# A change to a kernel

A Trainium2 kernel in raw Bass. Each change is traced through the code before it is run; then its result is given, and at the end why.

## The inputs

From the reference program:

~~~python
D_MODEL = 1024
BATCH = 1
SEQ = 512
DEPTH = 2
CHUNK = 64
CONV_W = 4
BR_W = 512
N_BRANCH = 3
DN_HEADS = 4
DN_DK = 128
DN_DV = 128
LRU_W = BR_W
LRU_BLOCKS = 8
LRU_BLK = LRU_W // LRU_BLOCKS
LRU_C = 8.0
LA_HEADS = 8
LA_HD = 64
LA_PAST = 8
LA_BAND = (LA_PAST + 1) * CHUNK
REL_CLIP = 128
MEM_LEN = 256
XA_HEADS = 4
XA_HD = D_MODEL // XA_HEADS
D_FF = 2816
ALPHA = (2 * DEPTH) ** 0.25
BETA = (8 * DEPTH) ** -0.25
LN_EPS = 1e-5
NORM_EPS = 1e-6
NEG_INF = -1e30
SPLITS = (DN_HEADS * DN_DK, DN_HEADS * DN_DK, DN_HEADS * DN_DV, DN_HEADS * DN_DV,
          DN_HEADS, DN_HEADS, LRU_W, LRU_W, LA_HEADS * LA_HD, LA_HEADS * LA_HD,
          LA_HEADS * LA_HD, N_BRANCH * D_MODEL)
N_IN = sum(SPLITS)
kernel_name = "hybrid_deltanet_rglru_chunkattn_deepnorm"
~~~

The reference program's inputs, by name, type and shape:

~~~text
x: float32 [1, 512, 1024]
mem: float32 [1, 256, 1024]
ln_g: float32 [2, 4, 1024]
ln_b: float32 [2, 4, 1024]
ffn_w12: float32 [2, 2, 1024, 5632]
ffn_w3: float32 [2, 2, 2816, 1024]
mix_w_in: float32 [2, 1024, 7688]
dn_conv_w: float32 [2, 4, 1536]
dn_a_log: float32 [2, 4]
dn_dt_bias: float32 [2, 4]
dn_norm_w: float32 [2, 128]
lru_conv_w: float32 [2, 4, 512]
lru_conv_b: float32 [2, 512]
lru_gate_w: float32 [2, 2, 8, 64, 64]
lru_gate_b: float32 [2, 2, 512]
lru_lambda: float32 [2, 512]
la_rel_bias: float32 [2, 8, 257]
w_branch: float32 [2, 3, 512, 1024]
mix_w_out: float32 [2, 1024, 1024]
xa_wq: float32 [2, 1024, 1024]
xa_wkv: float32 [2, 1024, 2048]
xa_wo: float32 [2, 1024, 1024]
~~~

## The kernel

This version passes the check below. Parts that the changes do not touch are left out, as marked.

~~~python
from contextlib import ExitStack
import numpy as np
import concourse.bass as bass
from concourse import mybir
F32 = mybir.dt.float32
F32R = mybir.dt.float32r
ALU = mybir.AluOpType
ACT = mybir.ActivationFunctionType
AX = mybir.AxisListType
P = 128
DEPTH = 2
SEQ = 512
# ... lines 13 to 19 left out
HA = 8
HDA = 64
# ... lines 22 to 24 left out
HN = 4
CH = SEQ // P
REL = 128
ALPHA = (2 * DEPTH) ** 0.25
LN_EPS = 1e-5
# ... lines 30 to 35 stand in the diff
PHASES = [("ffn_up0", 2 * KF, 2 * KF), ("ffn_down0", KD, 3 * KD), ("att_qk", 2 * KB, 2 * KB),
          ("att_v", CH, CH), ("lru_x", KB, KB), ("lru_g", KB, KB), ("mixer", 16 * HN, 13 * HN), ("mix_out", KD, KD), ("x_qa", 4, 4), ("mem_k", KD, KD),
# ... lines 38 to 44 left out
def mixer_tiles():
    tiles, unit = [], 0
    def add(kind, a, b, at=0, ends=True):
# ... lines 48 to 78 left out
    return tiles
MIXER = mixer_tiles()
MIXER_A = [sum(k[0] != "up" for k in MIXER[:t + 1]) for t in range(len(MIXER))]
MIXER_D = [sum(k[0] == "up" for k in MIXER[:t + 1]) for t in range(len(MIXER))]
INDEX = {k[:3]: t for t, k in enumerate(MIXER)}
# ... lines 84 to 90 stand in the diff
FILL |= {f"q{s}": 1 for s in range(1, LEVELS - 1)} | {f"qt{LEVELS - 1}": 1}
FILL |= {f"{x}{c}": 1 for x in "vo" for c in range(CH)}
# ... lines 93 to 95 left out
def filled_before(h, step):
    at = DN_PE.index((h, step))
    return min(FILL_END, 4 * PARTS[0] + FILL_LRU + sum(parts_before(*x) for x in DN_PE[:at + 1]))
def parts_before(h, step):
    return FILL_AHEAD.get((h, step), FILL.get(step, 0) if (h, step) in CORE else 0)
# ... lines 101 to 110 left out
P_LNG, P_LNB = 0, 4 * KD
# ... lines 112 to 128 left out
C_ID, C_CAUSAL, C_FLIP, C_LEVEL = 0, P, 2 * P, 3 * P
# ... lines 130 to 156 left out
        self.sem, self.per_layer, self.start = handle, per_layer, start
# ... lines 158 to 161 left out
        self.sem, self.steps, self.next, self.start = handle, steps, 0, start
        self.place = {step: n for n, step in enumerate(steps)}
        assert len(self.place) == len(steps)
    def after(self, layer, *step):
        return layer * len(self.steps) + (self.start + self.place[step] + 1)
    def before(self, layer):
        return layer * len(self.steps) + self.start
    def done(self, ins, *step):
        assert self.steps[self.next % len(self.steps)] == step, (step, self.steps[self.next % len(self.steps)])
        self.next += 1
        return ins.then_inc(self.sem, 1)
class Chain:
    def __init__(self, eng, handle):
        self.eng, self.sem, self.n = eng, handle, 0
# ... lines 176 to 179 left out
def delta_steps(ahead, beside, core, tail, end):
    steps = [x for s in range(LEVELS) for x in beside(s, 0, -1)] + ahead(0)
    for h in range(HN):
        steps += core(h, lambda s: beside(s, h + 1, h - 1))
        steps += tail(h, ahead(h + 1))
    return steps + end(HN - 1)
# ... lines 186 to 193 stand in the diff
        steps += (only(h - 1, "o_spread") if s == LEVELS - 1 else []) + only(h, f"p{s}") + beside(s) + (only(h, f"q{s}") if s < LEVELS - 1 else []) + only(h, f"qt{s}")
    return steps
def pe_tail(h, ahead):
    return (only(h, "w") + ahead[:1] + only(h, "v0", "o0", "s0", "v1", "o1", "s1") + ahead[1:]
# ... lines 198 to 204 stand in the diff
    return only(h, "w") + only(h - 1, "y_hi") + ahead + only(h, "o", "o_sq")
def dve_ahead(h):
    return only(h + 1, "conv1" if h else "conv0")
# ... lines 208 to 216 stand in the diff
    for s in range(1, LEVELS):
        steps += only(h, f"c{s + 1}") if s < LEVELS - 1 else []
        steps += (beside(s) if s not in DVE_LATE else []) + (only(h, f"n{s}") if s < LEVELS - 1 else []) + only(h, f"t{s}")
        steps += beside(s) if s in DVE_LATE else []
    return steps
# ... lines 222 to 231 stand in the diff
                  | {4 * p + 24: ("g_gate", p, 0) for p in range(KB)})
# ... lines 233 to 241 left out
def trunk(nc, xT, memT, stream, par_d, ba_w_d, gate_w_d, table_d, const_d, ext_d, outT):
    with ExitStack() as ctx:
        def sem(name):
            return ctx.enter_context(nc.semaphore(name))
        def sb(name, shape, dt=F32, scope=ctx):
            return scope.enter_context(nc.sbuf_tensor(name, shape, dt))
# ... lines 248 to 251 left out
        wh = sb("wh", [P, SLOTS, UNIT], F32R)
# ... lines 253 to 264 stand in the diff
        stat = sb("stat", [P, 5, CH])
# ... lines 266 to 270 left out
        with ExitStack() as mix:
            ych = sb("ych", [P, 2 * KB, SEQ], F32R, mix)
            with ExitStack() as lru_w:
                gate_w = sb("gate_w", [P, 2, KB, P], F32, lru_w)
            ycl = sb("ycl", [P, 2 * KB, SEQ], F32R, mix)
# ... lines 276 to 283 stand in the diff
                aq = sb("aq", [P, KB, SEQ], F32, att)
                ak = sb("ak", [P, KB, SEQ], F32, att)
                av = sb("av", [P, CH, BRW], F32, att)
                bias = sb("bias", [P, HA, 2 * P], F32, att)
# ... lines 288 to 298 left out
            with ExitStack() as dn:
                yah = sb("yah", [P, KB, SEQ], F32R, dn)
                yal = sb("yal", [P, KB, SEQ], F32R, dn)
                with ExitStack() as heads:
                    dt_ = sb("decay", [P, CH, P], F32, heads)
                    mt = sb("mt", [P, CH, P], F32, heads)
                    qk = sb("qk", [P, CH, P], F32, heads)
                    kg = sb("kg", [P, CH, P], F32, heads)
                    kd = sb("kd", [P, CH, P], F32, heads)
                    vk = sb("vk", [P, CH, P], F32, heads)
# ... lines 309 to 313 left out
                    vn = sb("vn", [P, P], F32, heads)
# ... lines 315 to 333 left out
        ident = const[:, C_ID:C_ID + P]
# ... lines 335 to 346 left out
        consts_set, waited_apart = sem("consts_set"), sem("waited_apart")
# ... lines 348 to 378 left out
        dn_pe, dn_act, dn_dve = (StepSignal(sem(n), steps) for n, steps in (("dn_pe", DN_PE), ("dn_act", DN_ACT), ("dn_dve", DN_DVE)))
# ... lines 380 to 388 left out
        aux = ctx.enter_context(nc.psum_tensor("aux", [P, 4, SEQ], F32))
        B4, B5, B6, B7 = (aux[:, n, :] for n in range(4))
# ... lines 391 to 398 left out
        def tiles(bank):
            bank = bank[:, :]
            return bank.rearrange("p (c m) -> p c m", c=CH)
# ... lines 402 to 424 left out
        def _(pool):
            pool.dma_start(const[:, :], const_d).then_inc(const_loaded, 16)
            pool.memset(ones[:, :], 1.0).then_inc(consts_set, 1)
            pool.memset(mean_w[:, :], 1.0 / DM).then_inc(consts_set, 1)
            pool.memset(eps_rms[:, :], NORM_EPS).then_inc(consts_set, 1)
# ... lines 430 to 435 stand in the diff
                pool.tensor_scalar(wh[:, s, :], raw[:, s, :], 1.0, 0.0, ALU.mult, ALU.add).then_inc(hi_step, 1)
# ... lines 437 to 455 left out
        def _(pe):
            def mm(out, w, x, start=True, stop=True):
                return pe.matmul(out, w, x, start=start, stop=stop, skip_group_check=True)
# ... lines 459 to 485 left out
            def simple_tile(l, name, n, ready=None, cols=slice(0, SEQ), rhs=of_x, i=0):
                free_bank(l, name, i * 4 + (n - 3))
                unit_here(l, i * 4 + (UNIT0[name] + n))
                unit(acc[:, n % 4, cols], n % SLOTS, range(KD), 0, rhs, True, True, ready).then_inc(acc_ready.sem, 1)
# ... lines 490 to 628 left out
            def attention(l):
# ... lines 630 to 656 left out
                for m in range(4):
                    mm(aux[:, m, :], flip, bias[:, 2 * m:2 * m + 2, :]).then_inc(bias_flipped.sem, 1)
# ... lines 659 to 712 left out
            def rg_lru(l):
                pe.wait_ge(lru_dve.sem, lru_dve.after(l, f"conv{KB - 1}"))
                pe.wait_ge(mix_par_loaded[0], l * 16 + 16)
                for p in range(KB):
                    if p >= 2:
                        pe.wait_ge(lru_dve.sem, lru_dve.after(l, f"xi{p - 2}"))
                    for g in range(2):
                        mm(aux[:, 2 * (p % 2) + g, :], gate_w[:, g, p, :], lc[:, p, :]).then_inc(lru_gates.sem, 1)
# ... lines 721 to 760 left out
            def delta(l):
                def dve(h, step):
                    pe.wait_ge(dn_dve.sem, dn_dve.after(l, h, step))
                def act(h, step):
                    pe.wait_ge(dn_act.sem, dn_act.after(l, h, step))
# ... lines 766 to 776 stand in the diff
                    return last
                def squares_summed(p):
                    act(p, "o_sq")
                    done(columns(2, lr[:, p, :]), p, "rms_cols")
                def beside(s, n, p):
                    if s == 1 and n < HN:
                        if n:
                            dve(n - 1, "qk")
# ... lines 785 to 811 stand in the diff
                    if n:
                        act(n - 1, "w")
                    for c in range(CH):
                        tok = slice(c * P, (c + 1) * P)
                        last = mm(tiles(B4)[:, c, :], k[:, tok], k[:, tok])
                    done(last, n, "kk")
                def keys_turned(n):
                    filled(n, "k_turned")
                    dve(n, "m")
                    for c in range(CH):
                        last = pe.transpose(tiles(B4)[:, c, :], dc2[n % 2][:, 1, c * P:(c + 1) * P], ident)
# ... lines 823 to 829 stand in the diff
                    filled(h, "v_turned")
                    if h:
                        dve(h - 1, "v3")
                    dve(h, "silu2")
                    for c in range(CH):
                        last = pe.transpose(tiles(B6)[:, c, :], dc[:, 2, c * P:(c + 1) * P], ident)
                    done(last, h, "v_turned")
# ... lines 837 to 843 stand in the diff
                    done(last, h, "kq")
                    filled(h, "inv0_turned")
                    dve(h, "t0")
                    act(h, "kg")
                    dve(h, "kd")
                    for c in range(CH):
                        last = pe.transpose(tiles(B4)[:, c, :], tt[:, c, :], ident)
                    done(last, h, "inv0_turned")
# ... lines 852 to 861 stand in the diff
                        if s > 1:
                            dve(h, f"n{s - 1}")
                        for c in range(CH):
                            last = mm(tiles(B4)[:, c, :], tiles(tmp[1])[:, c, :], tiles(tmp[0])[:, c, :])
# ... lines 866 to 880 left out
                    filled(h, "w")
                    dve(h, f"t{LEVELS - 1}")
                    for c in range(CH):
# ... lines 884 to 890 stand in the diff
                        if c:
# ... lines 892 to 894 left out
                        o = B6[:, 0:P]
                        last = mm(o, tt[:, c, :], vk[:, c, :], True, c == 0)
                        if c:
# ... lines 898 to 907 stand in the diff
                            mm(o, state[:, :], dc[:, 0, c * P:(c + 1) * P], True, False)
                        done(mm(o, vn[:, :], qk[:, c, :], c == 0, True), h, f"o{c}")
                        if c < CH - 1:
                            done(mm(B7[:, 0:P], kd[:, c, :], vn[:, :]), h, f"s{c}")
                        if c == 1 and h + 1 < HN:
                            keys_turned(h + 1)
            def delta_end(l):
                fill(l, parts_before(HN - 1, "rms_cols"))
                pe.wait_ge(dn_act.sem, dn_act.after(l, HN - 1, "o_sq"))
                for c in range(CH):
# ... lines 918 to 926 stand in the diff
                fill(l, len(mixer))
                wait_apart(pe, dn_dve.sem, dn_dve.after(l, HN - 1, "y_lo"))
# ... lines 929 to 1035 left out
                    last.then_inc(acc_ready.sem, 1)
                split_tiles(l, "x_out", 2, lambda d: [(UNIT0["x_out"] + d, k, k, None) for k in range(KD)])
# ... lines 1038 to 1044 stand in the diff
                ffn(l, 0, 0)
                attention(l)
# ... lines 1047 to 1060 left out
        def _(act):
            chain = Chain(act, act_step)
            def fn(out, in_, func, **kw):
                return act.activation(out, in_, func, **kw)
            def tile_ready(l, name, n):
                act.wait_ge(acc_ready.sem, acc_ready.at(l, TILE0[name] + 1) + n)
            def ffn_inner(l, which):
                up = f"ffn_up{which}"
                with act.Fori(0, KF // 2) as i:
                    for m in range(2):
                        tile_ready(l, up, i * 4 + 2 * m)
                        act.wait_ge(freed_d.sem, freed_d.at(l, FREE_D[up] + 2 * m) + i * 4)
                        fn(tmp[0][:, :], acc[:, 2 * m, :], ACT.Tanh, scale=0.5).then_inc(silu_th.sem, 1)
                        act.wait_ge(freed_d.sem, freed_d.at(l, FREE_D[up] + 2 * m + 2) + i * 4)
                        fn(hh[:, i * 2 + m, :], tmp[2][:, :], ACT.Copy).then_inc(inner_hi.sem, 1)
# ... lines 1076 to 1091 left out
            def layer_norm(l, norm, square, loads=None):
# ... lines 1093 to 1096 left out
                def row(d, half):
# ... lines 1098 to 1100 left out
                    affine.done(fn(xf[:, d, t], xf[:, d, t], ACT.Identity, scale=par[:, P_LNG + c:P_LNG + c + 1],
                                   bias=par[:, P_LNB + c:P_LNB + c + 1]), norm, half, d)
# ... lines 1103 to 1120 left out
            def attention(l):
                for n in range(2 * KB):
                    tile_ready(l, "att_qk", n)
                    dst, scale = (aq[:, n, :], HDA ** -0.5) if n < KB else (ak[:, n - KB, :], 1.0)
                    fn(dst, acc[:, n % 4, :], ACT.Copy, scale=scale).then_inc(freed_a.sem, 1)
                    if n == KB - 1:
                        delta_rows(l)
                for t in range(CH):
                    tile_ready(l, "att_v", t)
                    fn(av[:, t, :], acc[:, t, :], ACT.Copy).then_inc(freed_a.sem, 1)
                act.wait_ge(lam_arg.sem, lam_arg.at(l, 1))
                fn(lam[:, 2, :], lam[:, 1, :], ACT.Exp, scale=-1.0).then_inc(lam_exp.sem, 1)
                act.wait_ge(cols_ready.sem, cols_ready.at(l, 1))
                fn(cols[:, 2, :, :], cols[:, 0, :, :], ACT.Exp).then_inc(cols_exp.sem, 1)
                for m in range(2):
                    act.wait_ge(bias_flipped.sem, bias_flipped.at(l, m + 3))
                    fn(bias[:, 2 * m + 4:2 * m + 6, :], aux[:, m + 2, :].rearrange("p (h k) -> p h k", h=2),
                       ACT.Copy).then_inc(bias_copied_late.sem, 1)
                def turned_copy(n):
# ... lines 1140 to 1142 left out
                    fn(pt[:, 0:i + 1, i * P:(i + 1) * P], tiles(aux[:, 2 + n % 2, :])[:, 0:i + 1, :],
                       ACT.Copy).then_inc(turned_out.sem, 1)
                def out_copy(pair):
                    act.wait_ge(att_out.sem, att_out.at(l, 2 * pair + 2))
                    fn(ych[:, KB + pair, :], acc[:, pair % 2, :], ACT.Copy).then_inc(yc_hi.sem, 1)
                for n in range(HA * CH):
# ... lines 1149 to 1151 left out
                    fn(s, s, ACT.Exp, bias=neg_max[:, n:n + 1], accum_out=row_sum[:, n:n + 1]).then_inc(exps.sem, 1)
# ... lines 1153 to 1161 left out
            def lru_beside(l, n):
                step, p = LRU_BESIDE_ACT.get(n, (None, None))
                if step == "x":
                    tile_ready(l, "lru_x", p)
                    fn(lx[:, p, :], acc[:, 2 + p % 2, :], ACT.Copy).then_inc(freed_a.sem, 1)
                elif step == "g_sq":
# ... lines 1168 to 1171 left out
                    fn(lg[:, p, :], acc[:, 2 + p % 2, :], ACT.Copy).then_inc(freed_a.sem, 1)
# ... lines 1173 to 1175 left out
            def rg_lru(l):
                def dve(step):
                    act.wait_ge(lru_dve.sem, lru_dve.after(l, step))
                def own(step):
                    act.wait_ge(lru_act.sem, lru_act.after(l, step))
# ... lines 1181 to 1201 left out
                for p in range(KB):
                    if p in LRU_DRAIN:
                        drain(l, LRU_DRAIN[p])
                    dve(f"y{p}")
                    done(fn(ych[:, p, :], tmp[p % 2][:, :], ACT.Copy), f"y_hi{p}")
            def delta_rows(l):
# ... lines 1208 to 1210 left out
                fn(rows[32:32 + HN, :], B7[32:32 + HN, :], ACT.Tanh, scale=0.5).then_inc(beta_th.sem, 1)
            def mixer_tile(l, t):
                kind, a, b = MIXER[t][:3]
                tile_ready(l, "mixer", t)
                if kind == "proj":
                    if a and b < 3:
                        act.wait_ge(dn_dve.sem, dn_dve.after(l, a - 1, f"conv{b}"))
                    elif a >= 2:
                        act.wait_ge(dn_dve.sem, dn_dve.after(l, a - 2, "z_gate"))
                    fn(dx[:, b, :] if b < 3 else dz[:, a % 2, :], acc[:, t % 4, :], ACT.Copy).then_inc(freed_a.sem, 1)
# ... lines 1221 to 1229 left out
                fn(gt[:, slot, :], acc[:, t % 4, :], ACT.Tanh, scale=0.5).then_inc(freed_a.sem, 1)
            drained = [KB]
            def drain(l, count):
                while drained[0] < len(MIXER) and PARTS_TO[drained[0]] <= count:
                    if MIXER[drained[0]][0] != "up":
                        mixer_tile(l, drained[0])
                    drained[0] += 1
            def delta(l):
                act.wait_ge(cols_exp.sem, cols_exp.at(l, 1))
                def dve(h, step):
                    act.wait_ge(dn_dve.sem, dn_dve.after(l, h, step))
                def pe_(h, step):
# ... lines 1242 to 1250 stand in the diff
                    dve(p, "y")
                    done(fn(yah[:, p, :], li[:, p, :], ACT.Copy), p, "y_hi")
                def beside(s, n, p):
                    dc, hc = dc2[n % 2], hc2[n % 2]
# ... lines 1255 to 1261 left out
                    if s == 2 and n < HN:
# ... lines 1263 to 1270 left out
                        done(fn(sq_sum[:, :], dc[:, 0, :], ACT.Tanh, scale=0.5), n, "th0")
                    if s == 3 and n < HN:
                        dve(n, "silu0")
# ... lines 1274 to 1283 stand in the diff
                        if p >= 0:
                            z_tanh(p)
                def keys_out(n):
                    pe_(n, "k_turned")
                    for c in range(CH):
                        last = fn(kg[:, c, :], tiles(B4)[:, c, :], ACT.Identity, scale=cols[:, 2, c, n:n + 1],
                                  bias=eps_0[:, :])
                    done(last, n, "kg")
                for s in range(LEVELS):
                    beside(s, 0, -1)
# ... lines 1294 to 1300 stand in the diff
                        pe_(h, f"p{s}")
                        done(fn(tmp[2][:, :], B4, ACT.Copy), h, f"p{s}")
                        beside(s, h + 1, h - 1)
                    pe_(h, "w")
# ... lines 1305 to 1308 left out
                        keys_out(h + 1)
# ... lines 1310 to 1317 stand in the diff
                def split(d):
                    act.wait_ge(merged.sem, merged.at(l, d + 1))
                    fn(mh[:, d, :], xf[:, d, :], ACT.Copy).then_inc(merged_hi.sem, 1)
                for d in range(0, KD, 2):
                    drain(l, PARTS_TO[INDEX["gate", 0, d + 1]])
# ... lines 1323 to 1330 left out
            def memory_split(l):
                act.wait_ge(mem_loaded, l * 16 + 16)
                fn(meh[:, :, :], mraw[:, :, :], ACT.Copy).then_inc(mem_hi.sem, 1)
            def cross_attention(l):
                def query_out(name, n, d, bank):
                    tile_ready(l, name, n)
                    fn(xq[:, d, :], acc[:, bank, :], ACT.Copy, scale=(DM // HX) ** -0.5).then_inc(freed_a.sem, 1)
                def high(n):
# ... lines 1339 to 1341 left out
                    fn(wh[:, n % SLOTS, :], raw[:, n % SLOTS, :], ACT.Copy).then_inc(hi_by_act, 1)
# ... lines 1343 to 1345 left out
                for n in range(KD):
# ... lines 1347 to 1349 left out
                    fn(xk[:, n, :], acc[:, n % 4, 0:MEM], ACT.Copy).then_inc(freed_a.sem, 1)
# ... lines 1351 to 1357 left out
                def out_copy(h):
                    for m in range(2):
                        act.wait_ge(x_att_out.sem, x_att_out.at(l, 2 * h + m + 1))
                        fn(oh[:, 2 * h + m, :], acc[:, 2 + m, :], ACT.Copy).then_inc(xo_hi.sem, 1)
                for n in range(HX * CH):
# ... lines 1363 to 1371 left out
                    if n == X_VALUES_OUT:
                        for t in range(4):
                            tile_ready(l, "mem_v", t)
                            fn(xv[:, t // 2, (t % 2) * SEQ:(t % 2 + 1) * SEQ], acc[:, t, :], ACT.Copy).then_inc(freed_a.sem, 1)
# ... lines 1376 to 1385 left out
            for half in range(2):
                act.wait_ge(x_loaded[half], 16)
                for k in range(KD):
                    fn(xh[:, k, tokens(half)], xf[:, k, tokens(half)], ACT.Copy).then_inc(x_hi.sem, 1)
# ... lines 1390 to 1416 left out
        def _(dve):
            chain = Chain(dve, dve_step)
            link = chain.link
            tt_, ts_, stt_ = dve.tensor_tensor, dve.tensor_scalar, dve.scalar_tensor_tensor
# ... lines 1421 to 1424 left out
            def ffn_inner(l, which):
                up = f"ffn_up{which}"
                with dve.Fori(0, KF // 2) as i:
                    for m in range(2):
                        j = i * 2 + m
                        dve.wait_ge(silu_th.sem, silu_th.at(l, which * KF + 1) + j)
                        stt_(tmp[1][:, :], tmp[0][:, :], 1.0, acc[:, 2 * m, :], ALU.add, ALU.mult).then_inc(freed_d.sem, 1)
                        dve.wait_ge(freed_d.sem, freed_d.at(l, FREE_D[up] + 2 * m + 1) + i * 4)
                        tile_ready(l, up, i * 4 + (2 * m + 1))
                        tt_(tmp[2][:, :], tmp[1][:, :], acc[:, 2 * m + 1, :], ALU.mult).then_inc(freed_d.sem, 1)
                        dve.wait_ge(inner_hi.sem, inner_hi.at(l, which * KF + 1) + j)
                        low(hl[:, j, :], tmp[2][:, :], hh[:, j, :]).then_inc(inner_lo.sem, 1)
            def out_projection(l, name, norm, factor, parts=False):
                def tile(d, half):
                    t = tokens(half)
                    if parts and half != 1:
                        tt_(xf[:, d, :], xh[:, d, :].bitcast(F32), xl[:, d, :].bitcast(F32), ALU.add).then_inc(x_whole.sem, 1)
# ... lines 1442 to 1527 left out
            def attention(l):
                dve.wait_ge(mix_par_loaded[2], l * 16 + 16)
                dve.tensor_copy(ext[:, 0:P - 1], ext[:, P - 1:P].broadcast_to([HA, P - 1])).then_inc(ext_padded.sem, 1)
# ... lines 1531 to 1533 left out
                for m in range(2):
                    dve.wait_ge(bias_flipped.sem, bias_flipped.at(l, m + 1))
                    dve.tensor_copy(bias[:, 2 * m:2 * m + 2, :], aux[:, m, :].rearrange("p (h k) -> p h k", h=2)).then_inc(bias_copied.sem, 1)
                dve.wait_ge(bias_copied.sem, bias_copied.at(l, 2))
                dve.wait_ge(bias_copied_late.sem, bias_copied_late.at(l, 2))
                dve.memset(bias[0:P // 2, :, 3 * P // 2:2 * P], NEG).then_inc(bias_masked.sem, 1)
                dve.wait_ge(bias_masked.sem, bias_masked.at(l, 1))
                def normalise(n):
# ... lines 1542 to 1544 left out
                    ts_(s, s, inv_sum[:, n:n + 1], None, ALU.mult).then_inc(probs.sem, 1)
# ... lines 1546 to 1548 left out
                for n in range(HA * CH):
# ... lines 1550 to 1558 left out
                    tt_(sc[:, i, near], bank[:, near], bias[:, h, (0 if i else P):2 * P], ALU.add).then_inc(biased.sem, 1)
# ... lines 1560 to 1582 left out
            def lru_rates(l):
                lam_p = par[:, P_LAM:P_LAM + KB]
                link(ts_(lam[:, 0, :], lam_p, -1.0, None, ALU.mult))
                tt_(lam[:, 1, :], lam[:, 0, :], lam_p, ALU.max).then_inc(lam_arg.sem, 1)
                link(ts_(lam[:, 6:8, :], par[:, P_GB:P_GB + 2 * KB].rearrange("p (g k) -> p g k", g=2), 0.5, None, ALU.mult))
            def lru_rates_out(l):
# ... lines 1589 to 1591 left out
                ts_(lam[:, 5, :], lam[:, 5, :], LRU_C / 2, None, ALU.mult).then_inc(lam_ready.sem, 1)
# ... lines 1593 to 1608 left out
            def rg_lru(l):
                def act_(step):
                    dve.wait_ge(lru_act.sem, lru_act.after(l, step))
                done = lru_dve.done
                def own(step):
                    dve.wait_ge(lru_dve.sem, lru_dve.after(l, step))
# ... lines 1615 to 1635 left out
            def delta_rows(l):
# ... lines 1637 to 1641 left out
                tt_(tmp[0][r, :], tmp[0][r, :], row_f, ALU.max).then_inc(row_arg.sem, 1)
# ... lines 1643 to 1651 left out
                ts_(rows[b, :], rows[b, :], 0.5, 0.5, ALU.mult, ALU.add).then_inc(rows_ready.sem, 1)
                dve.wait_ge(rows_turned.sem, rows_turned.at(l, 1))
                link(dve.tensor_copy(cols[:, 1, :, :], tiles(B6)[:, :, 32:32 + HN]))
                dve.tensor_copy(cols[:, 0, :, :], tiles(B6)[:, :, 0:HN]).then_inc(cols_ready.sem, 1)
            drained = [KB]
            def mixer_tile(l, t):
# ... lines 1658 to 1663 left out
                if r == 1:
                    stt_(xf[:, d, :], gate, 1.0, acc[:, t % 4, :], ALU.add, ALU.mult).then_inc(freed_d.sem, 1)
                    return
                stt_(gate, gate, 1.0, acc[:, t % 4, :], ALU.add, ALU.mult).then_inc(freed_d.sem, 1)
# ... lines 1668 to 1670 left out
                tt_(xf[:, d, :], xf[:, d, :], gate, ALU.add).then_inc((partial if r else merged).sem, 1)
            def drain(l, count):
                while drained[0] < len(MIXER) and PARTS_TO[drained[0]] <= count:
                    if MIXER[drained[0]][0] == "up":
                        mixer_tile(l, drained[0])
                    drained[0] += 1
# ... lines 1677 to 1679 left out
            def delta(l):
                def act_(h, step):
                    dve.wait_ge(dn_act.sem, dn_act.after(l, h, step))
                def pe_(h, step):
                    drain(l, filled_before(h, step))
                    dve.wait_ge(dn_pe.sem, dn_pe.after(l, h, step))
                def own(h, step):
                    dve.wait_ge(dn_dve.sem, dn_dve.after(l, h, step))
                done = dn_dve.done
                def wide(x):
                    return x.rearrange("p (a b) -> p a b", a=1).broadcast_to([P, CH, P])
                def silu_of(n, m):
# ... lines 1692 to 1700 stand in the diff
                    done(stt_(z, z, 1.0, dz[:, p % 2, :], ALU.add, ALU.mult), p, "z_gate")
                def head_out(p):
                    pe_(p, "o_spread")
# ... lines 1704 to 1710 left out
                def beside(s, n, p):
                    dc, hc = dc2[n % 2], hc2[n % 2]
# ... lines 1713 to 1724 left out
                    if s == 2 and n < HN:
                        act_(n, "decay_exp")
                        done(tt_(dt_[:, :, :], dt_[:, :, :], wide(causal), ALU.mult), n, "decay")
                        silu_of(n, 0)
# ... lines 1729 to 1742 stand in the diff
                        if p >= 0:
                            z_gated(p)
# ... lines 1745 to 1758 stand in the diff
                    done(tt_(tiles(tmp[1]), mt[:, :, :], level_mask(0), ALU.mult), n, "c0")
                def keys_last(n):
                    act_(n, "kg")
# ... lines 1762 to 1769 left out
                for h in range(HN):
                    dc, hc = dc2[h % 2], hc2[h % 2]
# ... lines 1772 to 1780 left out
                    for s in range(1, LEVELS):
# ... lines 1782 to 1786 left out
                        if s < LEVELS - 1:
                            pe_(h, f"q{s}")
                            done(tt_(tmp[0][:, :], tmp[0][:, :], B7, ALU.subtract), h, f"n{s}")
                        pe_(h, f"qt{s}")
                        done(tt_(tt[:, :, :], tt[:, :, :], tiles(B6), ALU.subtract), h, f"t{s}")
                        if s in DVE_LATE:
# ... lines 1793 to 1799 stand in the diff
                        if c == 0:
                            done(dve.tensor_copy(state[:, :], B7[:, 0:P]), h, "s0")
                        else:
                            act_(h, "last_exp")
                            done(stt_(state[:, :], state[:, :], hc[:, 0, c:c + 1], B7[:, 0:P], ALU.mult, ALU.add), h, f"s{c}")
                        if h + 1 < HN:
# ... lines 1806 to 1812 stand in the diff
            def merge(l):
# ... lines 1814 to 1816 left out
                for d in range(0, KD, 2):
# ... lines 1818 to 1820 left out
                    drain(l, PARTS_TO[INDEX["up", 0, d + 1]])
# ... lines 1822 to 1824 left out
            def cross_attention(l):
                def normalise(n):
                    dve.wait_ge(x_exps.sem, x_exps.at(l, n + 1))
                    link(dve.reciprocal(x_inv[:, n:n + 1], x_sum[:, n:n + 1]))
                    ts_(x_sc(n), x_sc(n), x_inv[:, n:n + 1], None, ALU.mult).then_inc(x_probs.sem, 1)
# ... lines 1830 to 1839 left out
                        out_low(n // CH - 1)
# ... lines 1841 to 1847 stand in the diff
                    dve.wait_ge(x_hi.sem, half * KD + k + 1)
# ... lines 1849 to 1869 left out
def pack(x, mem, ln_g, ln_b, ffn_w12, ffn_w3, mix_w_in, dn_conv_w, dn_a_log, dn_dt_bias, dn_norm_w, lru_conv_w,
# ... lines 1871 to 1886 left out
    q, kk, v, z, bb, aa, lx_, lg_, aq_, ak_, av_, gl = np.split(
# ... lines 1888 to 1954 left out
~~~

## The check

Each version is built for the chip and then run in the instruction-level simulator with its race detector on. The run must end, and the outputs must be finite and agree with the reference within bounds. A version can fail by a data race, a semaphore race, a deadlock, NaN or inf, wrong values, a read of memory that it has not written, or a refusal by the build. The simulator fills memory that was never written with NaN and refuses most reads of bytes that still belong to an earlier tile.

## Change 1, to the kernel above

~~~diff
--- before.py
+++ after.py
@@ -30,6 +30,8 @@
 NORM_EPS = 1e-6
 NEG = -1e30
 LRU_C = 8.0
+DK = 128
+Q_EPS = 4 * NORM_EPS * DK
 UNIT = 1024
 SLOTS = 4
 LEVELS = 7
@@ -84,7 +86,7 @@
 PART = 2
 FILL_LRU = 12
 LRU_DRAIN = {0: 20, 1: 24, 3: 28}
-FILL_AHEAD = {(0, "norm_cols"): 10, (0, "k_spread"): 4, (0, "q_spread"): 2, (0, "kk"): 2, (0, "k_turned"): 2,
+FILL_AHEAD = {(0, "kk"): 6, (0, "norm_cols"): 6, (0, "k_turned"): 6,
               (HN - 1, "rms_cols"): 2, (HN - 1, "o_spread"): 2}
 FILL = {"v_turned": 1, "kq": 1, "inv0_turned": 1, "w": 1}
 FILL |= {f"p{s}": 2 if 1 < s < LEVELS - 1 else 1 for s in range(1, LEVELS)}
@@ -186,8 +188,7 @@
 def only(h, *steps):
     return [(h, x) for x in steps] if 0 <= h < HN else []
 def pe_beside(s, n, p):
-    return {1: only(n, "decay_rows"), 4: only(p, "rms_cols") + only(n, "norm_cols"), 5: only(n, "k_spread"),
-            6: only(n, "q_spread")}.get(s, [])
+    return {1: only(n, "decay_rows"), 4: only(p, "rms_cols") + (only(0, "kk") if n == 0 else []) + only(n, "norm_cols")}.get(s, [])
 def pe_core(h, beside):
     steps = only(h, "v_turned", "kq", "inv0_turned")
     for s in range(1, LEVELS):
@@ -198,7 +199,7 @@
             + only(h, "v2", "o2", "s2", "v3", "o3"))
 def act_beside(s, n, p):
     return {1: only(n, "exp_g", "th1"), 2: only(n, "decay_exp", "kd_exp", "last_exp", "sq1", "th0"), 3: only(n, "sq0"),
-            4: [(n - 1, "std")] + only(n, "th2") + only(p, "z_th")}.get(s, [])
+            4: only(n, "v_scale") + only(p, "std") + only(n, "th2") + only(p, "z_th")}.get(s, [])
 def act_core(h, beside):
     return only(h, "vk", "inv0") + [x for s in range(1, LEVELS) for x in only(h, f"p{s}") + beside(s)]
 def act_tail(h, ahead):
@@ -208,9 +209,9 @@
 def dve_beside(s, n, p):
     return {1: only(n, "g_last", "decay_min", "kd_arg", "silu1") + (only(n, "conv0") if n > 1 else []),
             2: only(n, "decay", "silu0") + (only(n, "conv2") if n else []),
-            4: [(n - 1, "rate")] + (only(0, "conv2") if n == 0 else []),
-            5: only(n, "k_normed", "silu2") + (only(1, "conv1") if n == 0 else []) + only(p, "z_gate"),
-            6: only(p, "o_normed", "y") + only(n, "q_normed")}.get(s, [])
+            4: only(p, "o_arg") + only(n, "k_sum", "q_sum", "k_inv", "k_rate") + only(p, "rate") + (only(0, "conv2") if n == 0 else []),
+            5: only(n, "silu2") + (only(1, "conv1") if n == 0 else []) + only(p, "z_gate"),
+            6: only(p, "o_normed", "y")}.get(s, [])
 DVE_LATE = (1, 2, 4)
 def dve_core(h, beside):
     steps = only(h, "t0", "c1", "qk", "q_dec") + dve_ahead(h)
@@ -222,10 +223,10 @@
 def dve_tail(h, ahead):
     return (only(h, "v0", "s0") + ahead[:1] + only(h - 1, "y_lo") + only(h, "v1", "s1") + ahead[1:2] + only(h, "v2", "s2")
             + ahead[2:] + only(h, "v3"))
-DN_PE = delta_steps(lambda n: only(n, "kk", "k_turned"), pe_beside, pe_core, pe_tail, lambda p: only(p, "rms_cols", "o_spread"))
-DN_ACT = delta_steps(lambda n: only(n, "kg"), act_beside, act_core, act_tail, lambda p: [(HN, "std")] + only(p, "z_th", "y_hi"))
+DN_PE = delta_steps(lambda n: only(n, *(("kk",) if n else ()), "k_turned"), pe_beside, pe_core, pe_tail, lambda p: only(p, "rms_cols", "o_spread"))
+DN_ACT = delta_steps(lambda n: only(n, "kg"), act_beside, act_core, act_tail, lambda p: only(p, "std", "z_th", "y_hi"))
 DN_DVE = only(0, "conv1", "conv0") + delta_steps(lambda n: only(n, "m", "c0", "kd"), dve_beside, dve_core, dve_tail,
-                     lambda p: [(HN, "rate")] + only(p, "z_gate", "o_normed", "y", "y_lo"))
+                     lambda p: only(p, "o_arg", "rate", "z_gate", "o_normed", "y", "y_lo"))
 CORE = {x for h in range(HN) for x in pe_core(h, lambda s: []) + pe_tail(h, [])}
 LRU_BESIDE_DVE = ({4 * p + 5 + n: ("conv", p, n) for p in range(KB) for n in range(4)}
                   | {4 * p + 21 + n: ("g_arg", p, n) for p in range(KB) for n in range(2)}
@@ -253,12 +254,13 @@
         wl = sb("wl", [P, SLOTS, UNIT], F32R)
         const = sb("const", [P, CONST])
         par = sb("par", [P, PAR])
-        sb("par_fill", [P, 40])
+        sb("par_fill", [P, 39])
         tmp = [sb(f"tmp{n}", [P, SEQ]) for n in range(4)]
         y_sum = sb("y_sum", [P, SEQ])
         sq_sum = sb("sq_sum", [P, SEQ])
         ones = sb("ones", [P, P])
         mean_w = sb("mean_w", [P, P])
+        eps_q = sb("eps_q", [P, 1])
         eps_rms = sb("eps_rms", [P, 1])
         eps_l2 = sb("eps_l2", [P, 1])
         eps_0 = sb("eps_0", [P, 1])
@@ -276,8 +278,12 @@
             rows = sb("rows", [P, SEQ], F32, mix)
             cols = sb("cols", [P, 3, CH, HN], F32, mix)
             hc2 = [sb(f"hc{n}", [P, 2, CH], F32, mix) for n in range(2)]
-            rates = sb("rates", [P, 3, CH], F32, mix)
-            sb("mix_fill", [P, 8], F32, mix)
+            k_sum = sb("k_sum", [P, CH], F32, mix)
+            k_rate2 = [sb(f"k_rate{n}", [P, CH], F32, mix) for n in range(2)]
+            q_sum2 = [sb(f"q_sum{n}", [P, CH], F32, mix) for n in range(2)]
+            v_scale2 = [sb(f"v_scale{n}", [P, CH], F32, mix) for n in range(2)]
+            o_rate = sb("o_rate", [P, CH], F32, mix)
+            sb("mix_fill", [P, 20], F32, mix)
             lam = sb("lam", [P, 8, KB], F32, mix)
             nea = sb("nea", [32, 2], F32, mix)
             with ExitStack() as att:
@@ -430,6 +436,7 @@
             pool.memset(eps_l2[:, :], 4 * NORM_EPS).then_inc(consts_set, 1)
             pool.memset(eps_0[:, :], 0.0).then_inc(consts_set, 1)
             pool.memset(rms_w[:, :], 4.0 / P).then_inc(consts_set, 1)
+            pool.memset(eps_q[:, :], Q_EPS * 4 * NORM_EPS).then_inc(consts_set, 1)
             def low(s):
                 pool.tensor_tensor(wl[:, s, :], raw[:, s, :], wh[:, s, :].bitcast(F32), ALU.subtract).then_inc(unit_split, 1)
             def split(i, s, by_act):
@@ -766,11 +773,11 @@
                 def filled(h, step):
                     fill(l, parts_before(h, step))
                 done = dn_pe.done
-                def spread(n, x, step):
-                    filled(n, step)
+                def out_spread(p):
+                    filled(p, "o_spread")
                     for c in range(CH):
-                        last = mm(tiles(B5)[:, c, :], rates[:, x, c:c + 1].broadcast_to([P, P]), ident)
-                    done(last, n, step)
+                        last = mm(tiles(B5)[:, c, :], o_rate[:, c:c + 1].broadcast_to([P, P]), ident)
+                    done(last, p, "o_spread")
                 def columns(x, of):
                     for c in range(CH):
                         last = mm(B5[:, x * CH + c:x * CH + c + 1], of[:, c * P:(c + 1) * P], rms_w[:, :] if x == 2 else ones[:, 0:1])
@@ -785,27 +792,27 @@
                         done(mm(B5, ident[0:HN, n:n + 1].broadcast_to([HN, P]), rows[0:HN, :]), n, "decay_rows")
                     if s == 4:
                         if n < HN:
-                            filled(n, "norm_cols")
+                            if n:
+                                filled(n, "norm_cols")
                             act(n, "exp_g")
                             dve(n, "decay_min")
                         else:
                             dve(n - 1, "qk")
                         if p >= 0:
                             squares_summed(p)
+                        if n == 0:
+                            dve(0, "silu1")
+                            keys_by_keys(0)
                         if n < HN:
+                            if n == 0:
+                                filled(n, "norm_cols")
                             act(n, "sq1")
                             columns(0, y_sum[:, :])
                             act(n, "sq0")
                             done(columns(1, sq_sum[:, :]), n, "norm_cols")
-                    if s == 5 and n < HN:
-                        dve(n - 1, "rate")
-                        spread(n, 0, "k_spread")
-                    if s == 6 and n < HN:
-                        if p >= 0:
-                            dve(p, "o_normed")
-                        else:
-                            dve(n, "k_normed")
-                        spread(n, 1, "q_spread")
+                def columns_read(n):
+                    dve(n, "q_sum")
+                    act(n, "v_scale")
                 def keys_by_keys(n):
                     filled(n, "kk")
                     k = dc2[n % 2][:, 1, :]
@@ -823,7 +830,6 @@
                     done(last, n, "k_turned")
                 for s in range(LEVELS):
                     beside(s, 0, -1)
-                keys_by_keys(0)
                 keys_turned(0)
                 for h in range(HN):
                     dc, hc = dc2[h % 2], hc2[h % 2]
@@ -837,7 +843,9 @@
                     filled(h, "kq")
                     if h:
                         act(h - 1, "o_sq")
-                    dve(h, "q_normed")
+                    else:
+                        columns_read(0)
+                    dve(h, "silu0")
                     for c in range(CH):
                         tok = slice(c * P, (c + 1) * P)
                         last = mm(tiles(B5)[:, c, :], dc[:, 1, tok], dc[:, 0, tok])
@@ -852,10 +860,9 @@
                     for s in range(1, LEVELS):
                         if s == LEVELS - 1 and h:
                             if h + 1 < HN:
-                                dve(h + 1, "k_normed")
-                            else:
-                                dve(h, "rate")
-                            spread(h - 1, 2, "o_spread")
+                                columns_read(h + 1)
+                            dve(h - 1, "rate")
+                            out_spread(h - 1)
                         filled(h, f"p{s}")
                         dve(h, f"c{s}")
                         act(h, "inv0" if s == 1 else f"p{s - 1}")
@@ -884,7 +891,7 @@
                         last = mm(tiles(B4)[:, c, :], kg[:, c, :], tt[:, c, :])
                     done(last, h, "w")
                     if h + 1 < HN:
-                        dve(h + 1, "k_normed")
+                        dve(h + 1, "silu1")
                         keys_by_keys(h + 1)
                     for c in range(CH):
                         filled(h, f"v{c}")
@@ -898,10 +905,10 @@
                             last = mm(o, tiles(tmp[2])[:, c, :], state[:, :], False, True)
                         done(last, h, f"v{c}")
                         filled(h, f"o{c}")
-                        if c == 0 and h + 1 < HN:
-                            dve(h + 1, "q_normed")
-                        elif c == 0 and h:
+                        if c == 0 and h:
                             dve(h - 1, "o_normed")
+                        elif c == 0:
+                            columns_read(1)
                         dve(h, f"v{c}")
                         o = tiles(B5)[:, c, :]
                         if c:
@@ -918,9 +925,9 @@
                     last = mm(B5[:, 2 * CH + c:2 * CH + c + 1], lr[:, HN - 1, c * P:(c + 1) * P], rms_w[:, :])
                 dn_pe.done(last, HN - 1, "rms_cols")
                 fill(l, parts_before(HN - 1, "o_spread"))
-                pe.wait_ge(dn_dve.sem, dn_dve.after(l, HN, "rate"))
+                pe.wait_ge(dn_dve.sem, dn_dve.after(l, HN - 1, "rate"))
                 for c in range(CH):
-                    last = mm(tiles(B5)[:, c, :], rates[:, 2, c:c + 1].broadcast_to([P, P]), ident)
+                    last = mm(tiles(B5)[:, c, :], o_rate[:, c:c + 1].broadcast_to([P, P]), ident)
                 dn_pe.done(last, HN - 1, "o_spread")
             def merge(l):
                 delta_end(l)
@@ -1038,7 +1045,7 @@
             pe.sem_inc(att_out.sem, 1)
             pe.sem_inc(x_att_out.sem, 1)
             pe.sem_inc(unit_begun, 1)
-            pe.wait_ge(consts_set, 6)
+            pe.wait_ge(consts_set, 7)
             pe.wait_ge(const_loaded, 16)
             for l in range(DEPTH):
                 mixer_at[0] = 0
@@ -1242,9 +1249,12 @@
                     drain(l, filled_before(h, step))
                     act.wait_ge(dn_pe.sem, dn_pe.after(l, h, step))
                 done = dn_act.done
-                def roots(a, b, step):
-                    done(fn(rates[:, a:b, :], B5[:, a * CH:b * CH].rearrange("p (x c) -> p x c", c=CH), ACT.Sqrt, bias=eps_l2[:, :]),
-                         step, "std")
+                def value_scale(n):
+                    pe_(n, "norm_cols")
+                    done(fn(v_scale2[n % 2][:, :], B5[:, 0:CH], ACT.Sqrt, scale=0.25, bias=eps_rms[:, :]), n, "v_scale")
+                def out_root(p):
+                    dve(p, "o_arg")
+                    done(fn(o_rate[:, :], o_rate[:, :], ACT.Sqrt, bias=eps_q[:, :]), p, "std")
                 def z_tanh(p):
                     done(fn(lr[:, p, :], dz[:, p % 2, :], ACT.Tanh, scale=0.5), p, "z_th")
                 def y_high(p):
@@ -1274,10 +1284,9 @@
                         done(fn(sq_sum[:, :], dc[:, 0, :], ACT.Square), n, "sq0")
                     if s == 4:
                         if n < HN:
-                            pe_(n, "norm_cols")
-                        else:
-                            pe_(p, "rms_cols")
-                        roots(0 if n < HN else 2, 3 if p >= 0 else 2, n - 1)
+                            value_scale(n)
+                        if p >= 0:
+                            out_root(p)
                         if n < HN:
                             dve(n, "conv2")
                             done(fn(y_sum[:, :], dc[:, 2, :], ACT.Tanh, scale=0.5), n, "th2")
@@ -1294,7 +1303,10 @@
                 keys_out(0)
                 for h in range(HN):
                     pe_(h, "v_turned")
-                    done(fn(vk[:, :, :], tiles(B6), ACT.Copy, scale=0.5), h, "vk")
+                    for c in range(CH):
+                        last = fn(vk[:, c, :], tiles(B6)[:, c, :], ACT.Identity, scale=v_scale2[h % 2][:, c:c + 1],
+                                  bias=eps_0[:, :])
+                    done(last, h, "vk")
                     pe_(h, "inv0_turned")
                     done(fn(tmp[0][:, :], B4, ACT.Copy), h, "inv0")
                     for s in range(1, LEVELS):
@@ -1310,8 +1322,7 @@
                     pe_(h, f"o{CH - 1}")
                     done(fn(li[:, h, :], B5, ACT.Copy), h, "o")
                     done(fn(lr[:, h, :], B5, ACT.Square), h, "o_sq")
-                pe_(HN - 1, "rms_cols")
-                roots(2, 3, HN)
+                out_root(HN - 1)
                 z_tanh(HN - 1)
                 y_high(HN - 1)
             def merge(l):
@@ -1692,9 +1703,21 @@
                     act_(n, f"th{m}")
                     th, x = (sq_sum, y_sum, y_sum)[m], dc2[n % 2][:, m, :]
                     done(stt_(x, th[:, :], 1.0, x, ALU.add, ALU.mult), n, f"silu{m}")
-                def inverse_roots(a, b, step):
-                    act_(step, "std")
-                    done(dve.reciprocal(rates[:, a:b, :], rates[:, a:b, :]), step, "rate")
+                def out_arg(p):
+                    pe_(p, "rms_cols")
+                    done(stt_(o_rate[:, :], q_sum2[p % 2][:, :], Q_EPS, B5[:, 2 * CH:3 * CH], ALU.mult, ALU.add), p, "o_arg")
+                def key_rate(n):
+                    pe_(n, "norm_cols")
+                    done(ts_(k_sum[:, :], B5[:, 0:CH], 4 * NORM_EPS, None, ALU.add), n, "k_sum")
+                    done(dve.tensor_copy(q_sum2[n % 2][:, :], B5[:, CH:2 * CH]), n, "q_sum")
+                    own(n, "k_sum")
+                    done(dve.reciprocal(k_sum[:, :], k_sum[:, :]), n, "k_inv")
+                    own(n, "k_inv")
+                    done(tt_(k_rate2[n % 2].rearrange("p (c a) -> p c a", a=1), k_sum.rearrange("p (c a) -> p c a", a=1),
+                             cols[:, 1, :, n:n + 1], ALU.mult), n, "k_rate")
+                def out_rate(p):
+                    act_(p, "std")
+                    done(dve.reciprocal(o_rate[:, :], o_rate[:, :]), p, "rate")
                 def z_gated(p):
                     act_(p, "z_th")
                     z = lr[:, p, :]
@@ -1729,14 +1752,16 @@
                         if n:
                             head_conv(l, n, 2)
                     if s == 4:
-                        drain(l, filled_before(n, "norm_cols") if n < HN else filled_before(p, "rms_cols"))
-                        inverse_roots(0 if n < HN else 2, 3 if p >= 0 else 2, n - 1)
+                        if p >= 0:
+                            out_arg(p)
+                        if n < HN:
+                            key_rate(n)
+                        if p >= 0:
+                            out_rate(p)
                         if n == 0:
                             head_conv(l, 0, 2)
                     if s == 5:
                         if n < HN:
-                            pe_(n, "k_spread")
-                            done(tt_(dc[:, 1, :], dc[:, 1, :], B5, ALU.mult), n, "k_normed")
                             silu_of(n, 2)
                             if n == 0:
                                 head_conv(l, 1, 1)
@@ -1745,14 +1770,12 @@
                     if s == 6:
                         if p >= 0:
                             head_out(p)
-                        if n < HN:
-                            pe_(n, "q_spread")
-                            done(stt_(dc[:, 0, :], dc[:, 0, :], float(P) ** -0.5, B5, ALU.mult, ALU.mult), n, "q_normed")
                 def keys_decayed(n):
                     own(n, "decay")
+                    own(n, "k_rate")
                     pe_(n, "kk")
                     for c in range(CH):
-                        last = stt_(mt[:, c, :], tiles(B4)[:, c, :], cols[:, 1, c, n:n + 1], dt_[:, c, :], ALU.mult, ALU.mult)
+                        last = stt_(mt[:, c, :], tiles(B4)[:, c, :], k_rate2[n % 2][:, c:c + 1], dt_[:, c, :], ALU.mult, ALU.mult)
                     done(last, n, "m")
                 def level_0(n):
                     own(n, "m")
@@ -1793,7 +1816,7 @@
                             beside(s, h + 1, h - 1)
                     for c in range(CH):
                         pe_(h, f"v{c}")
-                        done(ts_(vn[:, :], B6[:, 0:P], cols[:, 1, c, h:h + 1], None, ALU.mult), h, f"v{c}")
+                        done(ts_(vn[:, :], B6[:, 0:P], k_rate2[h % 2][:, c:c + 1], None, ALU.mult), h, f"v{c}")
                         if c == CH - 1:
                             break
                         pe_(h, f"s{c}")
@@ -1806,7 +1829,8 @@
                             (keys_decayed, level_0, keys_last)[c](h + 1)
                         if c == 0 and h:
                             y_low(h - 1)
-                inverse_roots(2, 3, HN)
+                out_arg(HN - 1)
+                out_rate(HN - 1)
                 z_gated(HN - 1)
                 head_out(HN - 1)
                 y_low(HN - 1)
@@ -1841,7 +1865,7 @@
                 normalise(HX * CH - 1)
                 out_low(HX - 1)
             dve.sem_inc(freed_d.sem, 4)
-            dve.wait_ge(consts_set, 6)
+            dve.wait_ge(consts_set, 7)
             dve.wait_ge(const_loaded, 16)
             for half in range(2):
                 for k in range(KD):
~~~

### Trace

1. Hunks in order.
 - `DK`, `Q_EPS` are new. `FILL_AHEAD` for head 0 becomes kk 6, norm_cols 6, k_turned 6 (18 against 20).
 - The step lists drop `k_spread`, `q_spread`, `k_normed`, `q_normed` and the (n-1)-indexed `std`/`rate`. They add `v_scale`, `o_arg`, `k_sum`, `q_sum`, `k_inv`, `k_rate`, and move `(0,"kk")` to s=4.
 - SBUF: `eps_q`; `rates` becomes `k_sum`, `k_rate2`, `q_sum2`, `v_scale2`, `o_rate`.
 - Pool gains a seventh memset on `consts_set`; PE and DVE wait for 7.
 - PE: `out_spread`, `columns_read`, changed waits for B5, raw keys in `kk`.
 - ACT: `value_scale` reads B5[:,0:4]; `out_root` works on `o_rate`; `vk` is four scaled copies.
 - DVE: `out_arg` reads B5[:,8:12]; `key_rate` reads B5[:,0:8]; `k_rate2` scales `m` and `v{c}`.

2. Do signal orders match the lists? PE, s=4, n=0: `keys_by_keys(0)` then `norm_cols`; the list gives kk then norm_cols. For n=2, p=0: rms_cols, norm_cols; the list agrees. ACT: v_scale, std, th2, z_th, as in code. DVE: o_arg, k_sum, q_sum, k_inv, k_rate, rate, as in code. The end lists o_arg, rate, z_gate, o_normed, y, y_lo match the calls. `StepSignal.done` asserts pass.

3. Is there a cycle at s=4 with p>=0? PE rms_cols needs `act(p,"o_sq")`; norm_cols needs sq1 and sq0, issued on ACT at s=2 and s=3. DVE o_arg needs rms_cols, ACT std needs o_arg, DVE rate needs std. ACT's v_scale before it needs only norm_cols. No cycle. For n=0, kk waits on silu1, which DVE issues at s=1. By ACT's norm_cols wait the drain target has risen from 10 to 12 fills, so head 1's conv1 at s=5 has more projections behind it than before. Later totals are 2 parts lower; the lines that place tiles are left out.

4. Is the algebra right? With r = 1/sqrt(sum+4eps) for keys, `k_rate` = beta r². Then beta r² (I + A beta r²)^-1 applied to V/r gives r times the true value, which raw keys need. `v_scale` = sqrt(0.25 sum + eps) = 0.5 sqrt(sum+4eps), which includes the 0.5 the old `vk` applied. Output is larger by sqrt(128(Q+4eps)). `o_arg` plus `eps_q` is 4 mean(o²) + 4 eps·128·(Q+4eps), exactly the scaled RMS argument. The values agree.

5. Are new names written before read? `v_scale2` for vk(0): `v_turned` waits `silu2`, which waits `th2`, whose `dn_act` count lies beyond v_scale's; the chain closes it. `k_rate2`: `own(n, "k_rate")`. `o_rate`: `dve(p,"o_arg")`, `act_(p,"std")`, `dve(h - 1, "rate")`. `eps_q` on ACT: reached through o_arg, which follows DVE's `consts_set` 7. `q_sum2[p%2]` is read by o_arg and rewritten by q_sum of n=p+2, later on the in-order DVE queue.

6. Operands: `out_arg` takes one SBUF and one PSUM tensor; `k_sum` and `q_sum` one PSUM tensor each. These are legal. `cols[:, 1, :, n:n+1]` is [128,4,1], as are the rearranged operands. `par_fill` is one float shorter and `eps_q` is new; the declared floats of these mix buffers grow from 20 to 52, a small amount.

7. B4 with kk(0) earlier: PE has waited on exp_g, decay_min and silu1, all after the LRU work in ACT and DVE order. For n>=1 `act(n-1, "w")` still stands. B4 closes.

8. B5, waits that went with removed blocks. Formerly `spread` waited on `rate`, and ACT's `roots` read all twelve columns once, after norm_cols. Now the readers are split. kq(0) waits `columns_read(0)`. o0 of head 0 waits `columns_read(1)`. `o_spread` inside heads 1 and 2 waits `columns_read(h + 1)` and `rate`; in head 3 `rate` alone, with no norm columns to read. o0 of later heads waits `o_normed`. Each write after norm_cols is guarded.

9. What of the write between rms_cols and norm_cols? Take h=1, n=2, p=0, s=4. PE: `squares_summed(p)` writes B5[:,8:12] and signals rms_cols. Next come `act(n, "sq1")` and `columns(0, y_sum[:, :])` into B5[:,0:4], then columns(1) into B5[:,4:8]. sq1 was issued at s=2, so it does not hold PE for anything at s=4.
 DVE: `out_arg(p)` does `pe_(p, "rms_cols")`, waiting on that count, then reads `B5[:, 2 * CH:3 * CH]`. Does any PE wait name o_arg before columns(0)? None: `columns_read` and `dve(h - 1, "rate")` come at s=6. So DVE's read and PE's eight following matmuls are unordered. Both cover all or many partitions of the one bank, B5.
 The columns are disjoint (8 to 11 against 0 to 7). The Trainium skill's PSUM page says a TensorE write and a VectorE read of one bank and quadrant collide even at disjoint columns, and that the guard goes by bank, not address. The old order had no such pair, since its first reader waited for norm_cols, the last write. The same happens for n=3, p=1.

10. Another pair: after norm_cols, ACT's `value_scale` and DVE's `k_sum` both read B5[:,0:4], each with only `pe_(n, "norm_cols")` between. The same page counts ScalarE-read with VectorE-read as a collision too. This occurs from n=0. Whether the simulator's detector marks read against read is not settled by these lines; step 9 includes a write and is the firmer case.

11. Does a wait order step 9 indirectly? Between rms_cols and columns(0) PE issues no fill for n=2: `filled(n,"norm_cols")` was called before `squares_summed`, and its count is zero for n>0. The sq0 wait before columns(1) refers to s=3. Nothing from DVE at s=4 intervenes.

12. Weighing: order, values and buffers hold. B5 is left with an unordered PE write and DVE read in one bank at heads 2 and 3, and unordered ACT and DVE reads from head 0. The forecast is a PSUM bank conflict reported as a race; the remaining doubt is a detector that compares only byte ranges.

Verdict before the run: it fails with a data race (chance of passing: 36 in 100).

### Result

The version failed with a data race.

~~~text
PsumBankConflict: PSUM bank conflict (core 0): Activation READ(aux) and the earlier DVE READ(aux) both use PSUM bank 5, partitions 0-31, and nothing orders them: the earlier instruction is DVE instruction #437 and engine Activation is only synchronized with DVE instructions through #432.
Prior Instruction I-17087 : DVE TensorCopy out=[dt.float32@q_sum0_set:[[4, 128], [1, 4]]] in=[dt.float32@aux_set+516:[[2048, 128], [1, 4]]]  update:S[dn_dve]++1
Current Instruction I-14123 : ACT Activation wait:S[dn_pe]>=3 out=[dt.float32@v_scale0_set:[[4, 128], [1, 4]]] in=[dt.float32@aux_set+512:[[2048, 128], [1, 4]], dt.float32@eps_rms_set:[[1, 128], [1, 1]], 0.25, 0] func=ActivationFunctionType.Sqrt  update:S[dn_act]++1
~~~

## Trying a fix

Step 10's pair: ACT `v_scale` reads `aux_set+512`; DVE instruction #437, `q_sum`, copies `aux_set+516`, the same bank 5. ACT waits only for `dn_pe` 3, `norm_cols`, and knows DVE through #432. One repair is to order these readers; it must also hold `o_arg` behind `norm_cols`, step 9's pair.

~~~diff
--- before.py
+++ after.py
@@ -1252,4 +1252,5 @@
                 def value_scale(n):
                     pe_(n, "norm_cols")
+                    dve(n, "q_sum")
                     done(fn(v_scale2[n % 2][:, :], B5[:, 0:CH], ACT.Sqrt, scale=0.25, bias=eps_rms[:, :]), n, "v_scale")
                 def out_root(p):
@@ -1754,4 +1755,6 @@
                     if s == 4:
                         if p >= 0:
+                            if n < HN:
+                                pe_(n, "norm_cols")
                             out_arg(p)
                         if n < HN:
~~~

PE's last column write now precedes `o_arg`, and `o_arg`, `k_sum` and `q_sum` all precede `v_scale`, so every pair on B5 is ordered. No count moves. DVE reaches `q_sum` using only earlier ACT steps, such as `sq0` and the copy `p4`, so no cycle shows. The remaining risk is the changed fill placement at head 0, whose tile waits are partly left out, or a fault that the early stop hid. Chance of passing: 77 in 100.

The patched version failed with a data race.

~~~text
RaceCondition: Single-core race (core 0)
WRITE(q_sum0) without proper synchronization with prior op READ(q_sum0) which is DVE instruction #559, but this WRITE is only synchronized with DVE instructions through #555.
Prior Instruction I-17327 : DVE TensorScalarPtr wait:S[dn_pe]>=55 out=[dt.float32@o_rate_set:[[4, 128], [1, 4]]] in=[dt.float32@q_sum0_set:[[4, 128], [1, 4]], 0.000512, dt.float32@aux_set+520:[[2048, 128], [1, 4]]] op0=AluOpType.mult reverse0=False op1=AluOpType.add reverse1=False apply_transpose=False is_tensor_scalar_addr=False is_scalar_tensor_tensor=True is_tensor_tensor_scan=False negate_second_output=False  update:S[dn_dve]++1
Current Instruction I-17330 : DVE TensorCopy out=[dt.float32@q_sum0_set:[[4, 128], [1, 4]]] in=[dt.float32@aux_set+516:[[2048, 128], [1, 4]]]  update:S[dn_dve]++1
~~~

### A second try, on top of the first

The bank conflict is gone; a second fault that it hid now shows. At s=4 for head 2, `out_arg(0)`, DVE instruction #559, reads `q_sum0` and bank columns at `aux_set+520`. `key_rate(2)` then runs `k_sum` and copies `aux_set+516` into `q_sum0`, because `q_sum2[n % 2]` picks the same buffer for heads 0 and 2. No wait names `o_arg`, so the copy is synchronized only through #555. The change's `q_sum` line in `key_rate` set this off, and step 5 wrongly took the in-order DVE queue as enough. A repair must wait for the reader's completion before the overwrite; `own(n - 2, "o_arg")` does so for heads 2 and 3. `k_sum` already has `own(n, "k_rate")` after its last read, and `o_rate` passes through PE or ACT between DVE uses.

~~~diff
--- before.py
+++ after.py
@@ -1711,4 +1711,6 @@
                     pe_(n, "norm_cols")
                     done(ts_(k_sum[:, :], B5[:, 0:CH], 4 * NORM_EPS, None, ALU.add), n, "k_sum")
+                    if n > 1:
+                        own(n - 2, "o_arg")
                     done(dve.tensor_copy(q_sum2[n % 2][:, :], B5[:, CH:2 * CH]), n, "q_sum")
                     own(n, "k_sum")
~~~

The wait names a signal that DVE has already issued in `DN_DVE` order, two steps earlier, so it cannot deadlock and adds no increment. It orders the read of `q_sum0` before its overwrite, and likewise `q_sum1` for head 3. In the second layer, the last `o_arg` readers lie behind `rate` and `o_spread`. The remaining doubt is an overwrite in heads 2 and 3 or the end section, not reached so far, whose waits are left out. Chance of passing: 80 in 100.

The patched version passed the check.

The run confirms both orders under the check, not on a chip. The patch cures both faults; ACT's `v_scale` gives up running beside DVE's B5 reads. The `if n < HN` wait was not tested alone and adds no order: `DVE_LATE` puts `o_arg` behind `qt4`, already past `norm_cols`, so "also hold `o_arg`" is false. "No wait names `o_arg`" is false too: ACT's `out_root` does. "A repair must wait" overstates: by the printed order a third `q_sum` buffer should serve too.

## Why change 1 failed

The rule for the first fault is in the first message and the Trainium skill's PSUM page: two engines on one bank and quadrant must be ordered, two reads and disjoint columns included. Before the change, ACT's `roots` alone read the sums that `columns` leaves in B5, and DVE inverted `rates` in SBUF after `std`.

The second fault's rule is the check's: an engine's overwrite needs a wait or an explicit drain that covers the earlier read, even when both are on DVE. A buffer picked by `n % 2` comes round again at the very s=4 where head n-2 is read. Before the change no head's query sum was kept while the next head's was taken: `roots` read it and DVE inverted it at the same s=4.

A chip would be harmed by the first fault when the reads overlap: that page measured PSUM_COLLISION and wrong read data for this engine pair. For the second fault the runs show only that the check refuses it, not that a chip would be harmed.

The trace in hindsight. Step 10 decided the first run: it names the ACT and DVE reads of B5 from n=0. Step 12 put a wrong cause first, and step 10's closing words, which call step 9 "the firmer case", are false.

Step 9, "DVE's read and PE's eight following matmuls are unordered", is false: `DVE_LATE` holds 4, so DVE runs that part after `pe_(h, f"qt{s}")`, and PE issues qt4 after `norm_cols`. Step 9's "The same happens for n=3, p=1", step 11's implied answer that no wait orders the pair, and step 12's "unordered PE write and DVE read" at "heads 2 and 3" fall with it. The first try repeated this error.

Step 5 let `q_sum2[p%2]` pass as "later on the in-order DVE queue"; the second run refused that, so step 12's "buffers hold" is false too.

Step 8, "read all twelve columns once", is false for n of 0 and 1, where `roots` read eight, and for its later calls without norm columns, which read four.

The first result settles step 10's doubt: the detector marks read against read.

To carry over. When a change gives a PSUM bank a second reading engine, check that a wait orders the two readers wherever they share a quadrant, even in disjoint columns. Before calling a write and a read unordered, follow the reader's earlier waits on the writer's later steps. When a buffer is reused, find the wait or explicit drain that covers its last read, on the same engine too.
